# A change to a kernel

A Trainium2 kernel in raw Bass. Each change is traced through the code before it is run; then its result is given, and at the end why.

## The inputs

From the reference program:

~~~python
D_MODEL = 1024
BATCH = 1
SEQ = 512
DEPTH = 1
DEC_BATCH = 8
DEC_SEQ = 1
PAST_LEN = 2048
PAGE_SIZE = 128
N_META = 16
GLA_HEADS = 4
GLA_DK = 64
GLA_DV = 128
GLA_LOWRANK = 16
GLA_GATE_TAU = 16.0
GLA_CHUNK = 64
SWA_HEADS = 8
SWA_KV_HEADS = 2
SWA_HEAD_DIM = 64
SWA_GROUP = SWA_HEADS // SWA_KV_HEADS
WINDOW = 128
SWA_BLOCK = 128
NUM_BUCKETS = 32
MAX_DISTANCE = 128
N_EXPERTS = 32
TOP_K = 4
D_FF = 1024
SWIGLU_ALPHA = 1.702
SWIGLU_LIMIT = 7.0
MOE_BLOCK = 128
RMS_EPS = 1e-6
GLA_QK = GLA_HEADS * GLA_DK
GLA_V = GLA_HEADS * GLA_DV
SWA_Q = SWA_HEADS * SWA_HEAD_DIM
SWA_KV = SWA_KV_HEADS * SWA_HEAD_DIM
MIX_WIDTH = GLA_V + SWA_Q
IN_SIZES = (GLA_QK, GLA_QK, GLA_V, GLA_V, GLA_LOWRANK, SWA_Q, SWA_KV, SWA_KV)
D_IN = GLA_QK * 2 + GLA_V * 2 + GLA_LOWRANK + SWA_Q + SWA_KV * 2
kernel_name = "hymba_gla_swa_sink_moe_step"
_drawn_inputs = setup_inputs
def setup_inputs(seed: int = 0) -> dict:
    key = jax.random.key(seed)
    ks = iter(jax.random.split(key, 32))
    f32 = jnp.float32
    def nrm(shape, scale=1.0):
        return jax.random.normal(next(ks), shape, f32) * scale
    def gain(shape):
        return 1.0 + nrm(shape, 0.1)
    return {
        "x_prompt": nrm((BATCH, SEQ, D_MODEL)),
        "x_sample": nrm((DEC_BATCH, DEC_SEQ, D_MODEL)),
        "state_gla": nrm((DEPTH, DEC_BATCH, GLA_HEADS, GLA_DK, GLA_DV)),
        "cache_swa_k": nrm((DEPTH, DEC_BATCH, WINDOW, SWA_KV_HEADS, SWA_HEAD_DIM)),
        "cache_swa_v": nrm((DEPTH, DEC_BATCH, WINDOW, SWA_KV_HEADS, SWA_HEAD_DIM)),
        "meta_tokens": nrm((N_META, D_MODEL)),
        "rel_bias_table": nrm((NUM_BUCKETS, SWA_HEADS), 0.5),
        "g_mix": gain((DEPTH, D_MODEL)),
        "w_in": nrm((DEPTH, D_MODEL, D_IN), D_MODEL ** -0.5),
        "w_a_up": nrm((DEPTH, GLA_LOWRANK, GLA_QK), GLA_LOWRANK ** -0.5),
        "b_a": nrm((DEPTH, GLA_QK), 0.1),
        "g_gla_out": gain((DEPTH, GLA_DV)),
        "g_swa_out": gain((DEPTH, SWA_Q)),
        "attn_sinks": nrm((DEPTH, SWA_HEADS), 0.5),
        "w_out": nrm((DEPTH, MIX_WIDTH, D_MODEL), MIX_WIDTH ** -0.5),
        "g_ffn": gain((DEPTH, D_MODEL)),
        "w_router": nrm((DEPTH, D_MODEL, N_EXPERTS), D_MODEL ** -0.5),
        "b_router": nrm((DEPTH, N_EXPERTS), 0.01),
        "w_up": nrm((DEPTH, N_EXPERTS, D_MODEL, 2 * D_FF), D_MODEL ** -0.5),
        "b_up": nrm((DEPTH, N_EXPERTS, 2 * D_FF), 0.01),
        "w_down": nrm((DEPTH, N_EXPERTS, D_FF, D_MODEL), D_FF ** -0.5),
        "b_down": nrm((DEPTH, N_EXPERTS, D_MODEL), 0.01),
        "g_final": gain((D_MODEL,)),
    }
def setup_inputs(seed=0):
    import zlib
    import numpy as np
    out = dict(_drawn_inputs(seed))
    spreads = {}
    factors = {'attn_sinks': 8.0, 'b_up': 8.0, 'b_down': 8.0}
    for name, (base, spread) in spreads.items():
        noise = np.random.default_rng([zlib.crc32(name.encode()), seed]).standard_normal(out[name].shape)
        drawn = base * np.exp(spread * noise) if base else spread * noise
        out[name] = jnp.asarray(drawn.astype(out[name].dtype))
    for name, factor in factors.items():
        out[name] = (out[name] * factor).astype(out[name].dtype)
    return out
~~~

## The kernel

This version passes the check below. Parts that the changes do not touch are left out, as marked.

~~~python
import math
from contextlib import ExitStack
import concourse.bass as bass
from concourse import mybir
F32 = mybir.dt.float32
F32R = mybir.dt.float32r
BF16 = mybir.dt.bfloat16
I32 = mybir.dt.int32
U32 = mybir.dt.uint32
ALU = mybir.AluOpType
ACT = mybir.ActivationFunctionType
AX = mybir.AxisListType.X
P = 128
D = 1024
KT = D // P
SEQ, META, NS = 512, 16, 8
SMALL = META + NS
PT = SEQ // P
NTILE = PT + 1
T = SMALL + SEQ
HALF = T // 2
TOK = SEQ + NS
GH, DK, DV, LOWRANK, CHUNK = 4, 64, 128, 16, 64
QH, KVH, HD, WIN = 8, 2, 64, 128
NE, TOPK, FF = 32, 4, 1024
# ... lines 26 to 35 left out
SUB = 64
MAXBLK = NE + TOK * TOPK // SUB
BLKS = MAXBLK + 3
EXTRA = (TOK - 1) // SUB
FAR = 65536.0
UNIT = 2048
UPU, DNU = 8, 4
UPB = UPU + DNU
HF = D // 2
SQRT_HD = HD ** -0.5
NVEC = 2 * KT + 2
SLOT = [9, 11, 10, 5, 6, 0, 1, 2, 3, 4, 7, 8]
def moe_layer(nc, x_prompt, x_sample, state_gla, cache_k, cache_v, meta, bias_tab, g_mix, w_in, w_a_up, b_a,
# ... lines 49 to 57 left out
    with ExitStack() as ctx:
        def sem(name):
            return ctx.enter_context(nc.semaphore(name))
        base = (nc.sbuf_base + 31) // 32 * 32
        room = (nc.sbuf_usable_end - base) // 32 * 32
        ctx.enter_context(nc.sbuf_tensor("arena", [P, (room - 64) // 4], F32))
        class Region:
            def __init__(self, start, end):
                self.at, self.end = start, end
            def __call__(self, name, shape, dt=F32):
                n = math.prod(shape[1:]) * (2 if dt == BF16 else 4)
                t = nc.alloc_sbuf_tensor_at(name, list(shape), dt, offset=base + self.at)
                self.at += (n + 31) // 32 * 32
                assert self.at <= self.end, (name, self.at, self.end)
                return t
        RAW0, SPL0 = 0, UPB * UNIT * 4
        WORK0 = SPL0 + 8 * UNIT * 4
        KEEP0 = WORK0 + 9 * D * 4
        END = room - 64
# ... lines 77 to 93 stand in the diff
        far_half = keep("far_half", [P, 1])
        row_idx = keep("row_idx", [P, 1], I32)
        out_idx = keep("out_idx", [P, 1], I32)
        out_idx_all = keep("out_idx_all", [P, BLKS], I32)
        R = Region(RAW0, SPL0)
        raw = R("raw", [P, UPB, UNIT])
        R = Region(SPL0, SPL0 + KT * T * 4)
# ... lines 101 to 108 left out
        R = Region(SPL0 + KT * T * 4, WORK0 - 4 * D)
# ... lines 110 to 131 left out
        R = Region(RAW0, SPL0)
# ... lines 133 to 139 left out
        R = Region(SPL0, KEEP0)
# ... lines 141 to 151 left out
        B = Region(gla0 + 3 * 2 * T * 4, R.at)
        skew_src = B("skew_src", [P, QH, 3 * P])
        ks_rows = R("ks_rows", [P, NTILE, 2, P])
        gv0 = R.at
        v_gate = R("v_gate", [P, NTILE, 2, GH * DV])
# ... lines 157 to 163 stand in the diff
        gaT = R("gaT", [P, T])
        m_keep = R("m_keep", [P, NTILE, NE], BF16)
        vecT = R("vecT", [P, NVEC])
# ... lines 167 to 175 left out
        before = R("before", [P, P], BF16)
        ones_b = R("ones_b", [P, P], BF16)
# ... lines 178 to 241 left out
        zT = nc.alloc_sbuf_tensor_at("zT", [P, 2, T], F32, offset=base + gla0 + 6 * 2 * T * 4)
        z_l = nc.alloc_sbuf_tensor_at("z_l", [P, 2, T], F32, offset=base + gla0 + 3 * 2 * T * 4)
        scan_keep = nc.alloc_sbuf_tensor_at("scan_keep", [P, T], F32, offset=base + gla0 + 4 * 2 * T * 4)
# ... lines 245 to 256 stand in the diff
        colp_psum, colp_copied = sem("colp_psum"), sem("colp_copied")
        rowp_psum, gv_copied, sig_made, sv_copied, gate_made = (
            sem("rowp_psum"), sem("gv_copied"), sem("sig_made"), sem("sv_copied"), sem("gate_made"))
        soft_ready, decay_ready, exps_ready, gla_ready = sem("soft_ready"), sem("decay_ready"), sem("exps_ready"), sem("gla_ready")
        rowsT_psum, rowsT_copied, kv_psum, state_made = sem("rowsT_psum"), sem("rowsT_copied"), sem("kv_psum"), sem("state_made")
        a_psum, a_masked, o_psum, o_copied = sem("a_psum"), sem("a_masked"), sem("o_psum"), sem("o_copied")
        diags_made, outer_psum, s_state_made = sem("diags_made"), sem("outer_psum"), sem("s_state_made")
        ksT_psum, ksT_copied, s_score_psum, s_shifted, s_exp, s_probs = (
            sem("ksT_psum"), sem("ksT_copied"), sem("s_score_psum"), sem("s_shifted"), sem("s_exp"), sem("s_probs"))
        s_pT_psum, s_pT_copied, s_pv_psum, s_o_copied = sem("s_pT_psum"), sem("s_pT_copied"), sem("s_pv_psum"), sem("s_o_copied")
        score_psum, max_ready, exp_done, pT_psum, pT_copied, pv_psum, pv_copied = (
            sem("score_psum"), sem("max_ready"), sem("exp_done"), sem("pT_psum"), sem("pT_copied"), sem("pv_psum"), sem("pv_copied"))
        m_var, m_root, mix_ready, mixT_psum, mixT_ready, out_psum, small_made = (
            sem("m_var"), sem("m_root"), sem("mix_ready"), sem("mixT_psum"), sem("mixT_ready"), sem("out_psum"), sem("small_made"))
        x2_var, x2_root, h2_ready, h2_stored = sem("x2_var"), sem("x2_root"), sem("h2_ready"), sem("h2_stored")
        h2T_psum, h2T_ready, part_psum, part_copied, lg_psum, top_ready, gate_exp, routed = (
            sem("h2T_psum"), sem("h2T_ready"), sem("part_psum"), sem("part_copied"), sem("lg_psum"), sem("top_ready"), sem("gate_exp"), sem("routed"))
        pos_psum, over_made, over_psum, table_made = sem("pos_psum"), sem("over_made"), sem("over_psum"), sem("table_made")
# ... lines 275 to 289 stand in the diff
        t_loaded, t_diags, t_pairs = [sem(f"t_loaded{t}") for t in range(NTILE)], sem("t_diags"), sem("t_pairs")
        t_rest_loaded, T_REST = ld_x, 32
        ld_gfinal, t_summed, t_root, t_y, t_stored = sem("ld_gfinal"), sem("t_summed"), sem("t_root"), sem("t_y"), sem("t_stored")
        dve_own, act_own, pool_own = sem("dve_own"), sem("act_own"), sem("pool_own")
# ... lines 294 to 297 left out
        COLP = ([("ga", w_a_cols, 0), ("sk", w_a_cols, SK - GA), ("z0", None, 0), ("z1", None, P)]
# ... lines 299 to 307 left out
        class Own:
            def __init__(self, eng, s, start=0):
                self.eng, self.s, self.start, self.n = eng, s, start, 0
            def step(self, ins):
                ins.then_inc(self.s, 1)
                self.n += 1
                return ins
            def settle(self):
                self.eng.wait_ge(self.s, self.start + self.n)
# ... lines 317 to 323 stand in the diff
        def block_count(e):
            return e.value_load(NB_ROW, min_val=NE, max_val=MAXBLK)
        def scattered_blocks(e):
            return e.value_load(blk_row[0:1, 2 * BLKS + 1:2 * BLKS + 2], min_val=NE - 1, max_val=MAXBLK - 1)
        def sent_blocks(e):
            return e.value_load(blk_row[0:1, 2 * BLKS + 2:2 * BLKS + 3], min_val=NE - 2, max_val=MAXBLK - 2)
        def expert(e, b):
            if isinstance(b, int) and b == 0:
                return 0
            at = slice(b, b + 1) if isinstance(b, int) else bass.ds(b, 1)
            return e.value_load(blk_row[0:1, at], min_val=0, max_val=NE - 1)
        def is_new(e, b):
            at = slice(BLKS + b, BLKS + b + 1) if isinstance(b, int) else bass.ds(b + BLKS, 1)
            return e.value_load(blk_row[0:1, at], min_val=0, max_val=1)
        def column(b):
            return slice(b, b + 1) if isinstance(b, int) else bass.ds(b, 1)
# ... lines 340 to 345 stand in the diff
            own = Own(pool, pool_own)
            made = Own(pool, consts)
            pool.memset(ident[:], 0.0).then_inc(pool_own, 1)
# ... lines 349 to 353 left out
            made.do(pool.affine_select(out=ident[:], in_=ident[:], compare_op=ALU.not_equal, fill=1.0, base=0,
                               pattern=[[-1, P]], channel_multiplier=1))
            pool.memset(w_a_sb[:], 0.0).then_inc(w_a_cleared, 1)
            pool.memset(b_col[:], 0.0).then_inc(w_a_cleared, 1)
            pool.memset(skew_src[:, :, 0:P], MASKED).then_inc(flanks, 1)
            pool.memset(skew_src[:, :, 2 * P:3 * P], MASKED).then_inc(flanks, 1)
            made.do(pool.affine_select(out=before[:], in_=before[:], compare_op=ALU.is_gt, fill=0.0, base=0,
                               pattern=[[1, P]], channel_multiplier=-1))
            own.do(pool.affine_select(out=same_chunk[:], in_=same_chunk[:], compare_op=ALU.is_ge, fill=0.0, base=0,
                                      pattern=[[1, P]], channel_multiplier=-1))
            made.do(pool.memset(same_chunk[0:CHUNK, CHUNK:P], 0.0))
            made.do(pool.affine_select(out=row_ok[:], in_=row_ok[:], compare_op=ALU.is_ge, fill=0.0, base=-META,
                               pattern=[[0, 1]], channel_multiplier=1))
            made.do(pool.memset(ones_b[:], 1.0))
            made.do(pool.memset(ones_f[:], 1.0))
            made.do(pool.iota(slots_row[:], pattern=[[1, P]], base=0, channel_multiplier=0,
# ... lines 370 to 379 stand in the diff
                first = SEQ - META if t == 0 else P * (t - 1)
                made.do(pool.iota(slot_cols[:, t, 0:1], pattern=[[0, 1]], base=0, channel_multiplier=2,
                          allow_small_or_imprecise_dtypes=True))
                made.do(pool.memset(slot_cols[:, t, 1:2], 2.0 * first))
                made.do(pool.iota(slot_cols[:, t, 4:5], pattern=[[0, 1]], base=0, channel_multiplier=2 * TOPK,
                          allow_small_or_imprecise_dtypes=True))
                made.do(pool.memset(slot_cols[:, t, 5:6], 2.0 * TOPK * first))
            made.do(pool.memset(slot_cols[:, :, 2:4], 0.0))
            made.do(pool.memset(slot_cols[:, :, 2:3], -FAR))
            made.do(pool.memset(slot_cols[:, :, 7:8], -FAR))
            made.do(pool.memset(slot_rank[:], 0.0))
# ... lines 391 to 397 stand in the diff
            pool.memset(scan_keep[:, META:SMALL], 0.0).then_inc(scan_set, 1)
            pool.memset(scan_keep[:, SMALL:T:CHUNK], 0.0).then_inc(scan_set, 1)
            pool.wait_ge(rowp_psum, NROWP)
            made.do(pool.memset(zeros[:], 0.0))
# ... lines 402 to 405 left out
            pool.sem_inc(y_free, 1)
# ... lines 407 to 409 left out
            def gather(b):
# ... lines 411 to 418 left out
                pool.sem_inc(rows_asked, 1)
# ... lines 420 to 434 left out
            nb = block_count(pool)
# ... lines 436 to 438 left out
            last = scattered_blocks(pool)
            with pool.Fori(2, last) as b:
                gather(b + 2)
                pool.wait_ge(scattered, 16 * b - 16)
                pool.sem_inc(y_free, 1)
                scatter(b - 1, out_idx, y_rows)
            last = scattered_blocks(pool)
# ... lines 446 to 448 left out
            pool.sem_inc(y_free, 1)
        @block.sync
        def _(sp):
            def load_up(e, j, cond):
                src = w_up[0, column(e)].rearrange("a (p c) n -> c p (a n)", c=UPU)[j]
                if cond is None:
                    sp.dma_start(raw[:, SLOT[j], :], src).then_inc(landed[j], 16)
                else:
                    sp.sem_inc(weights_asked, 1)
                    sp.dma_start(raw[:, SLOT[j], :], src, cond=cond).then_inc(landed[j], 16)
            def load_down(e, j, cond):
                src = w_down[0, column(e)].rearrange("a (p c r) n -> c p (a r n)", c=DNU, r=2)[j]
                if cond is None:
                    sp.dma_start(raw[:, SLOT[UPU + j], :], src).then_inc(landed[UPU + j], 16)
                else:
                    sp.sem_inc(weights_asked, 1)
                    sp.dma_start(raw[:, SLOT[UPU + j], :], src, cond=cond).then_inc(landed[UPU + j], 16)
            sp.dma_start(x_sb[0:META, 0, :], meta).then_inc(ld_x[0], 16)
            sp.dma_start(x_sb[META:SMALL, 0, :], x_sample.rearrange("b s d -> (b s) d")).then_inc(ld_x[0], 16)
            for i in range(PT):
# ... lines 469 to 477 stand in the diff
                for j0, j1 in ((0, WIN - 16), (WIN - 16, WIN - 1)):
                    sp.dma_start(dst[j0:j1, :, :], src[0, :, j0 + 1:j1 + 1].rearrange("b j g d -> j b (g d)")).then_inc(ld_sample, 16)
# ... lines 480 to 541 left out
            nb = block_count(sp)
# ... lines 543 to 580 left out
            for t, (n, first_row, token) in enumerate(parts):
                dst = y_s.rearrange("b s d -> (b s) d") if t == 0 else y_p[0, token:token + n, :]
# ... lines 583 to 586 left out
        def _(act):
            own = Own(act, act_own)
            with nc.allow_non_contiguous_dma(reason="columns of small tables"):
                act.dma_start(tab_sb[:], bias_tab).then_inc(ld_tables, 16)
                act.dma_start(hot_sb[:], bucket_hot).then_inc(ld_tables, 16)
                act.dma_start(vec_rows[0:KT, :], g_mix[0].rearrange("(k p) -> k p", p=P)).then_inc(ld_gmix, 16)
                act.dma_start(vec_rows[KT:KT + GH, :], g_gla[0:1, :].to_broadcast([GH, P])).then_inc(ld_gmix, 16)
                act.dma_start(vec_rows[KT + GH:2 * KT, :], g_swa[0].rearrange("(k p) -> k p", p=P)).then_inc(ld_gmix, 16)
                act.dma_start(vec_rows[2 * KT:NVEC, :], b_a[0].rearrange("(k p) -> k p", p=P)).then_inc(ld_gmix, 16)
# ... lines 596 to 606 left out
            act.sem_inc(skew_filled, 1)
            act.wait_ge(w_a_cleared, 2)
            with nc.allow_non_contiguous_dma(reason="columns of small tables"):
                for i in range(4):
                    act.dma_start(w_a_sb[32 * i:32 * i + LOWRANK, :], w_a_up[0]).then_inc(ld_small, 16)
                act.dma_start(b_col[0:NE, :], b_router[0].rearrange("(p a) -> p a", a=1)).then_inc(ld_small, 16)
                act.dma_start(sink_col[:], sinks[0].rearrange("(p a) -> p a", a=1)).then_inc(ld_small, 16)
# ... lines 614 to 619 stand in the diff
                half = slice(HALF * (n % 2), HALF * (n % 2) + HALF)
                src = ps[:, n % 4, 0:HALF]
# ... lines 622 to 629 left out
                dst, func, kw = {
# ... lines 631 to 636 left out
                act.activation(dst, src, func, **kw).then_inc(colp_copied, 1)
# ... lines 638 to 643 left out
            act.activation(z_l[:], z_l[:], ACT.Ln, bias=1.0).then_inc(soft_ready, 1)
# ... lines 645 to 650 left out
            def roots(t):
                r = rows[t]
# ... lines 653 to 659 stand in the diff
                own.step(act.activation(gate[0:SMALL, 0, half], ps[QUAD[2 + i], 4, 0:256], ACT.Copy))
            own.step(act.activation(sv[0:SMALL, 0, :], ps[0:SMALL, 5, 0:P], ACT.Copy))
            for i in range(2):
                half = slice(GH * DV // 2 * i, GH * DV // 2 * (i + 1))
                own.step(act.activation(sig_small[:, half], ps[QUAD[2 + i], 4, 0:256], ACT.Sigmoid))
            own.settle()
            act.sem_inc(gv_copied, 1)
            act.sem_inc(sig_made, 1)
            act.sem_inc(sv_copied, 1)
# ... lines 669 to 719 left out
            def finish(t):
# ... lines 721 to 726 left out
                act.wait_ge(ld_small, LOADED_SMALL)
                act.activation(lg_parts[:, 0:r], ps[:, 7, 0:r], ACT.Identity, bias=b_col[:]).then_inc(part_copied, 1)
# ... lines 729 to 731 left out
            for t in range(NTILE):
# ... lines 733 to 740 left out
                    move_pT(t + 1)
                if t < PT:
# ... lines 743 to 748 stand in the diff
                act.activation(x_hold[:], x_rows[:], ACT.Copy).then_inc(x_held, 1)
            def sigmoid(b):
                act.wait_ge(g_ready, b + 1)
                act.activation(act_s[:], act_g[:], ACT.Sigmoid, scale=ALPHA).then_inc(sigm_ready, 1)
            def y_out(b):
                act.wait_ge(dn_used, DNU * b + 3 * DNU)
                act.wait_ge(y_free, b + 1)
                act.activation(y_rows[:], ps[:, 2, :], ACT.Copy).then_inc(y_ready, 1)
            act.sem_inc(y_ready, 1)
            for b, dst in ((0, xT_first), (1, xT)):
                for a in range(2):
                    act.wait_ge(x0_psum, 2 * b + a + 1)
                    for h in range(2):
                        act.activation(dst[SUB * h:SUB * h + SUB, 4 * a:4 * a + 4], turned(a, h), ACT.Copy).then_inc(xT_ready, 4)
            act.sem_inc(x_held, 1)
            sigmoid(0)
# ... lines 765 to 772 stand in the diff
            act.activation(t_hitT_ahead[:, 0:4, :], ps[:, 3, :].rearrange("p (t q) -> p t q", t=4), ACT.Copy).then_inc(hitT_copied, 1)
            act.activation(t_hitT_ahead[:, 4, :], ps[:, 4, 0:P], ACT.Copy).then_inc(hitT_copied, 1)
# ... lines 775 to 777 left out
            act.wait_ge(hitT_psum, 3)
            act.activation(t_hitT[:, 0:4, :], ps[:, 3, :].rearrange("p (t q) -> p t q", t=4), ACT.Copy).then_inc(hitT_copied, 1)
            act.activation(t_hitT[:, 4, :], ps[:, 4, 0:P], ACT.Copy).then_inc(hitT_copied, 1)
            act.activation(small_hitT[:], ps[:, 4, P:P + SMALL], ACT.Copy).then_inc(hitT_copied, 1)
            act.wait_ge(dn_used, DNU * nb + 2 * DNU)
            act.activation(y_last[:], ps[:, 2, :], ACT.Copy).then_inc(hitT_copied, 1)
            for t in range(NTILE):
# ... lines 785 to 787 left out
                act.activation(t_stat[0:r, t, 1:2], t_stat[0:r, t, 0:1], ACT.Sqrt, scale=1.0 / D, bias=t_eps[0:r, :]).then_inc(t_root, 1)
        @block.vector
        def _(dve):
            own = Own(dve, dve_own)
            step, settle, do = own.step, own.settle, own.do
# ... lines 793 to 816 left out
            dve.wait_ge(vec_psum, 1)
            do(dve.tensor_copy(vecT[:], ps[:, 3, 0:NVEC]))
            dve.sem_inc(vec_ready, 1)
# ... lines 820 to 823 left out
            x_inverse(3)
            take_hT(1)
# ... lines 826 to 840 stand in the diff
            for r in range(2):
                step(dve.tensor_tensor_scan(decay[:, r, :], scan_keep[:], z_l[:, r, :], 0.0, ALU.mult, ALU.add))
            settle()
            for r in range(2):
                step(dve.tensor_tensor(ks[:, r, 0:META], decay[:, r, META - 1:META].to_broadcast([P, META]),
# ... lines 846 to 851 left out
            dve.sem_inc(decay_ready, 1)
# ... lines 853 to 857 left out
            dve.sem_inc(gla_ready, 1)
# ... lines 859 to 863 left out
            dve.wait_ge(consts, NCONST)
# ... lines 865 to 887 left out
            def take_states(p):
                dve.wait_ge(kv_psum, p + 1)
                for c in ((0,) if p == 0 else (2 * p - 1, 2 * p)):
                    src = ps[:, state_bank(c), 0:256].rearrange("p (r v) -> p r v", r=2)
# ... lines 892 to 902 left out
            for b in range(NS):
                dve.wait_ge(outer_psum, b // 2 + 1)
                for r in range(2):
                    src = ps[:, b // 2, 256 * (b % 2) + P * r:256 * (b % 2) + P * r + P]
# ... lines 907 to 931 left out
            def take_gla(t):
                r = rows[t]
                bank = 2 if t else 0
                dst = mix if t else mix_small
# ... lines 936 to 971 left out
            def gla_variance(t):
                r = rows[t]
                scratch = a_gla[0:r].rearrange("p h q -> p (h q)") if t else var_small[:]
                src = mix if t else mix_small
# ... lines 976 to 978 left out
            def variances(t):
                r = rows[t]
                scratch = a_gla[0:r].rearrange("p h q -> p (h q)") if t else var_small[:]
                src = mix if t else mix_small
# ... lines 983 to 1094 left out
            def compare(at):
                everywhere = [P, NTILE, 2, SUB]
                dve.tensor_tensor(hit[:], slots_row[:, 1:SUB + 1].unsqueeze(1).unsqueeze(1).to_broadcast(everywhere),
                                  at.unsqueeze(3).to_broadcast(everywhere),
                                  ALU.is_equal).then_inc(hit_ready, 1)
# ... lines 1100 to 1109 left out
            def indices(o, b):
                dve.wait_ge(list_psum, b + 1)
                if not (isinstance(b, int) and b == 0):
                    dve.wait_ge(gathered, 16 * b)
                o.do(dve.tensor_reduce(found[:], ps[:, 5, 0:8].rearrange("p (a c) -> p a c", a=2), AX, ALU.add))
# ... lines 1115 to 1131 stand in the diff
            all_many = rank_many[:, NE - 1:NE]
            step(dve.tensor_scalar(blk_count[:], blk_count[:], 1.0, None, ALU.add))
            step(dve.tensor_scalar(weight[:, 0:1], all_many, -1.0, NE + 1.0, ALU.mult, ALU.add))
# ... lines 1135 to 1148 left out
            dve.sem_inc(order_made, 1)
# ... lines 1150 to 1159 left out
            settle()
            do(dve.tensor_reduce(blk_cols[:, 0:3], one_hot[:, 0:3, :], AX, ALU.add))
            do(dve.tensor_scalar(blk_cols[:, 2:3], blk_cols[:, 2:3], pidx[:], -float(SUB), ALU.subtract, ALU.mult))
            for i in range(3):
                step(dve.tensor_scalar(blk_diag[:, i, :], ident[0:BLKS, 0:BLKS], blk_cols[0:BLKS, i:i + 1], None, ALU.mult))
# ... lines 1165 to 1171 stand in the diff
            for i in (1, 2):
                step(dve.tensor_scalar(blk_row[0:1, 2 * BLKS + i:2 * BLKS + i + 1], blk_cols[0:1, 3:4], -float(i), None, ALU.add))
            settle()
            dve.sem_inc(table_made, 1)
            dve.sem_inc(mixer_left, 1)
            dve.wait_ge(mixer_left, 4)
            dve.wait_ge(slots_cleared, CLEARED)
# ... lines 1179 to 1187 stand in the diff
                dve.tensor_scalar(act_l[:], ps[:, 1, :], LIMIT, -LIMIT, ALU.min, ALU.max).then_inc(up_read, 1)
            def swiglu(o, b):
                dve.wait_ge(up_read, b + 1)
# ... lines 1191 to 1200 left out
            def turn_x(b, part):
                early = 6
                first, last = ((0, early), (early, UPU))[part]
                dve.wait_ge(x_held, b)
                dve.wait_ge(up_used, UPU * b + (last - UPU))
# ... lines 1206 to 1211 left out
            def gate_hits(o, b):
# ... lines 1213 to 1218 left out
                o.step(dve.tensor_tensor(t_hit[:], slots_row[:, 1:SUB + 1].unsqueeze(1).unsqueeze(1).to_broadcast([P, NTILE, 2, SUB]),
                                         t_shift[:].unsqueeze(2).unsqueeze(2).to_broadcast([P, NTILE, 2, SUB]), ALU.is_equal))
                o.do(dve.tensor_tensor(t_rank[:], t_rank[:], gates[:], ALU.mult))
                o.do(dve.tensor_reduce(t_gate[:], t_rank[:], AX, ALU.add))
                dve.tensor_tensor(t_hit[:], t_hit[:], t_gate[:].unsqueeze(2).unsqueeze(2).to_broadcast([P, NTILE, 2, SUB]),
                                  ALU.mult).then_inc(hits_made, 1)
# ... lines 1225 to 1236 stand in the diff
            swiglu(own, 0)
            before_loop = own.n
            last = scattered_blocks(dve)
            with dve.Fori(1, last) as b:
                STEPS = 5
# ... lines 1242 to 1265 stand in the diff
            dve.wait_ge(aT_ready, 8 * last)
# ... lines 1267 to 1280 stand in the diff
            def last_norm(t):
                r = rows[t]
                dve.wait_ge(t_root, t + 1)
# ... lines 1284 to 1296 left out
            def add_products(t):
# ... lines 1298 to 1301 left out
                dve.sem_inc(t_summed, 1)
# ... lines 1303 to 1317 left out
        def _(pe):
            mm = nc.tensor.matmul
# ... lines 1320 to 1340 left out
            def column_product(n):
                name, w, c0 = COLP[n // 2]
# ... lines 1343 to 1420 left out
            for b in range(NS):
                for h in range(GH):
                    part, pair = head(h)
                    at = 256 * (b % 2) + DV * pair
# ... lines 1425 to 1468 left out
            def score(t):
# ... lines 1470 to 1476 left out
                for h in (0, 4, 1, 5, 2, 6, 3, 7):
# ... lines 1478 to 1480 left out
                    dst = ps[:, h // 2, 256 * (h % 2):256 * (h % 2) + 256]
# ... lines 1482 to 1497 left out
            def gla(t):
# ... lines 1499 to 1504 left out
                for pair in range(2):
                    for h in (2 * pair, 2 * pair + 1):
                        mm(ps[:, 2 + h % 2, o_at(h)], a_gla[:, h, :], gv[:, t, DV * h:DV * h + DV], start=True, stop=False,
                           skip_group_check=True)
# ... lines 1509 to 1514 left out
            def attend(t):
                def turn(g):
                    for part in range(2):
                        q = 4 * (t - 1) + 2 * g + part
                        c0, n = (P - META, META) if t == 1 and part == 0 else (P * part, P)
# ... lines 1520 to 1524 left out
                def weigh(g):
                    pe.wait_ge(pT_copied, 4 * (t - 1) + 2 * g + 2)
                    n = META if t == 1 else P
                    for i in range(4):
                        dst = ps[:, g, P * i:P * i + P]
# ... lines 1530 to 1541 left out
            def mix_out(t):
                r = rows[t]
                src = mix if t else mix_small
# ... lines 1545 to 1619 left out
            for t in range(NTILE + 1):
                dst = ps[:, 0, NE * t:NE * t + NE]
                for i in range(t):
                    ins = mm(dst, ones_b[:], m_keep[:, i, :], start=(i == 0), stop=(i == NTILE - 1))
# ... lines 1624 to 1634 stand in the diff
                    for c in range(4):
# ... lines 1636 to 1647 stand in the diff
                pe.wait_ge(over_made, 1)
                mm(ps[:, 1, 0:3 * BLKS], ones_f[:], blk_diag[:].rearrange("p a b -> p (a b)"), start=True, stop=True).then_inc(over_psum, 1)
            def up_unit(b, j, rows_in, banks):
                pe.wait_ge(landed[j], 16 * b + 16)
                for bank in range(2):
# ... lines 1653 to 1683 stand in the diff
                    for r in range(2):
# ... lines 1685 to 1698 stand in the diff
                    r = rows[t]
                    ins = pe.transpose(ps[:, 3 + t // 4, P * (t % 4):P * (t % 4) + r], t_hit[0:r, t].rearrange("p a s -> p (a s)"),
                                       ident[0:r, 0:r])
                ins.then_inc(hitT_psum, 1)
# ... lines 1703 to 1705 left out
            pe.sem_inc(dn_used, 2 * DNU)
            table()
            first_up()
            pe.wait_ge(table_made, 1)
            nb = block_count(pe)
            with pe.Fori(1, nb) as b:
                up(b)
                down(b - 1, aT)
            def rows_ahead(t):
                r = rows[t]
# ... lines 1716 to 1722 stand in the diff
                r = rows[t]
                pe.wait_ge(t_rest_loaded[t], T_REST)
                for n in range(2):
                    for k in range(2):
                        ins = mm(ps[0:r, pair_bank(t) + n, :], t_diag[0:r, t, k, 0:r], slot_pair(t, 1)[0:r, k, 512 * n:512 * n + 512],
# ... lines 1728 to 1743 left out
            pe.wait_ge(hitT_copied, 6)
            rows_ahead(1)
            pe.wait_ge(t_diags, 2 * (NTILE - FIRST_SHARED))
            pe.wait_ge(hitT_copied, 7)
# ... lines 1748 to 1789 left out
~~~

## The check

Each version is built for the chip and then run in the instruction-level simulator with its race detector on. The run must end, and the outputs must be finite and agree with the reference within bounds. A version can fail by a data race, a semaphore race, a deadlock, NaN or inf, wrong values, a read of memory that it has not written, or a refusal by the build. The simulator fills memory that was never written with NaN and refuses most reads of bytes that still belong to an earlier tile. The race detector takes semaphore waits and drains, with what follows from them, as order. Queue order serves between TensorE's matmuls and transposes, except in the row-tile case below; on another engine it does not order a compute instruction's write after an earlier compute instruction's read, whatever the distance. It also counts as data races, when nothing orders them, two engines on one PSUM bank and 32-partition quadrant, reads included; two matmuls from different row tiles of one tiling mode into one bank and quadrant; and two Pool instructions in which different Q7 cores both read or both write the same 16 partitions, the cores being counted from each operand's start partition. A wait on an engine's compute instruction covers its earlier compute instructions. Most reads of SBUF or PSUM bytes last written under another tensor's name are refused, padding included.

## Change 1, to the kernel above

~~~diff
--- before.py
+++ after.py
@@ -77,17 +77,14 @@
         keep = Region(KEEP0, END)
         ident = keep("ident", [P, P])
         slots_row = keep("slots_row", [P, P])
-        bias_parts = keep("bias_parts", [P, 3 * D], BF16)
+        up_rows = keep("up_rows", [P, 2, HF])
+        down_rows = keep("down_rows", [P, HF])
         pos_table = keep("pos_table", [P, NTILE, NE])
         slot_rank = keep("slot_rank", [P, NTILE, NE], BF16)
         gates = keep("gates", [P, NTILE, TOPK])
-        blk_expert = keep("blk_expert", [P, BLKS])
         blk_start = keep("blk_start", [P, BLKS])
         blk_row = keep("blk_row", [1, 2 * BLKS + 3], I32)
-        expert_of_row = keep("expert_of_row", [P, 1])
         hit = keep("hit", [P, NTILE, 2, SUB], BF16)
-        sel_up = keep("sel_up", [P, SUB], BF16)
-        sel_dn = keep("sel_dn", [P, SUB], BF16)
         shifted = keep("shifted", [P, NTILE])
         slot_cols = keep("slot_cols", [P, NTILE, 8], BF16)
         found = keep("found", [P, 2])
@@ -157,7 +154,6 @@
         gv, gate = v_gate[:, :, 0, :], v_gate[:, :, 1, :]
         t_x2 = [v_gate[:, t].rearrange("p a n -> p (a n)") for t in range(NTILE)]
         assert gv0 > WORK0 - 4 * D
-        b_stage = Region(gv0, R.at)("b_stage", [3 * NE, 3 * D])
         sv = R("sv", [P, NTILE, KVH * HD])
         states = R("states", [P, NS, 2, DV])
         w_a_sb = R("w_a_sb", [P, GH * DK])
@@ -245,12 +241,12 @@
         ps = ctx.enter_context(nc.psum_tensor("ps", [P, 8, 512], F32))
         ld_x = [sem(f"ld_x{t}") for t in range(NTILE)]
         ld_win = [sem(f"ld_win_{c}") for c in "abcd"]
-        ld_tables, ld_gmix, ld_small, ld_biases = sem("ld_tables"), sem("ld_gmix"), sem("ld_small"), sem("ld_biases")
+        ld_tables, ld_gmix, ld_small = sem("ld_tables"), sem("ld_gmix"), sem("ld_small")
         ld_wout, ld_sample, ld_new_rows, ld_attn = sem("ld_wout"), sem("ld_sample"), sem("ld_new_rows"), sem("ld_attn")
         ld_xr, skew_written, skew_read, o_moved = sem("ld_xr"), sem("skew_written"), sem("skew_read"), sem("o_moved")
         outputs, caches_stored, small_out = sem("outputs"), sem("caches_stored"), sem("small_out")
         vec_psum, vec_ready, w_a_cleared = sem("vec_psum"), sem("vec_ready"), sem("w_a_cleared")
-        consts, flanks, parts_made, scan_set = sem("consts"), sem("flanks"), sem("parts_made"), sem("scan_set")
+        consts, flanks, scan_set = sem("consts"), sem("flanks"), sem("scan_set")
         x_var, x_root, x_rstd, hn_ready = sem("x_var"), sem("x_root"), sem("x_rstd"), sem("hn_ready")
         hT_psum, hT_ready = sem("hT_psum"), sem("hT_ready")
         skew_psum, skew_filled = sem("skew_psum"), sem("skew_filled")
@@ -275,15 +271,16 @@
         order_made, order_psum = sem("order_made"), sem("order_psum")
         mixer_left = sem("mixer_left")
         slots_cleared, CLEARED = ld_tables, 3 * 16
-        hits_made, hitT_psum, hitT_copied = parts_made, vec_psum, vec_ready
+        hits_made, hitT_psum, hitT_copied = sem("hits_made"), vec_psum, vec_ready
         landed = [sem(f"landed{j}") for j in range(UPB)]
         rows_asked, weights_asked = sem("rows_asked"), sem("weights_asked")
         up_used, dn_used = sem("up_used"), sem("dn_used")
         hit_ready, list_psum, idx_ready, gathered = sem("hit_ready"), sem("list_psum"), sem("idx_ready"), sem("gathered")
         out_idx_ready, y_free, x_held = sem("out_idx_ready"), sem("y_free"), sem("x_held")
         xT_ready, x0_psum = sem("xT_ready"), sem("x0_psum")
-        sel_up_ready, sel_dn_ready, up_bias_done, dn_bias_done = (
-            sem("sel_up_ready"), sem("sel_dn_ready"), sem("up_bias_done"), sem("dn_bias_done"))
+        ld_up_rows, ld_down_rows = sem("ld_up_rows"), sem("ld_down_rows")
+        rows_seen, banks_written, up_seeded, down_seeded = (
+            sem("rows_seen"), sem("banks_written"), sem("up_seeded"), sem("down_seeded"))
         g_ready, up_read, sigm_ready, a_ready = sem("g_ready"), sem("up_read"), sem("sigm_ready"), sem("a_ready")
         aT_ready = sem("aT_ready")
         y_ready, scattered = sem("y_ready"), sem("scattered")
@@ -317,7 +314,7 @@
             def do(self, ins):
                 self.step(ins)
                 self.settle()
-        NCONST = 20 + 4 * NTILE
+        NCONST = 16 + 4 * NTILE
         def pair_bank(t):
             return (0, 4, 6, 2, 0)[t]
         NB_ROW = blk_row[0:1, 2 * BLKS:2 * BLKS + 1]
@@ -340,6 +337,7 @@
         FIRST_BANKS, TURN_BANKS = (7, 4), (3, 6)
         def turned(a, h):
             return ps[0:SUB, TURN_BANKS[a], :].rearrange("p (c h s) -> p h c s", c=4, h=2)[:, h]
+        ROWS_LANDED = 2 * 16
         block = ctx.enter_context(nc.Block())
         @block.gpsimd
         def _(pool):
@@ -370,10 +368,6 @@
                       allow_small_or_imprecise_dtypes=True))
             made.do(pool.iota(pidx[:], pattern=[[0, 1]], base=0, channel_multiplier=1,
                       allow_small_or_imprecise_dtypes=True))
-            for j in range(3):
-                made.do(pool.iota(expert_of_row[NE * j:NE * j + NE, :], pattern=[[0, 1]], base=0, channel_multiplier=1,
-                          allow_small_or_imprecise_dtypes=True))
-            made.do(pool.memset(expert_of_row[3 * NE:P, :], -1.0))
             made.do(pool.memset(m_keep[:], 0.0))
             assert made.n == NCONST - 4 * NTILE - 7
             for t in range(NTILE):
@@ -391,7 +385,8 @@
             made.do(pool.memset(far_half[0:SUB, :], FAR))
             made.do(pool.memset(far_half[SUB:P, :], FAR + 1.0))
             made.do(pool.memset(gates[:], 0.0))
-            own.do(pool.memset(bias_parts[3 * NE:P, :], 0.0))
+            pool.memset(up_rows[:], 0.0).then_inc(w_a_cleared, 1)
+            pool.memset(down_rows[:], 0.0).then_inc(w_a_cleared, 1)
             pool.wait_ge(skew_written, 16)
             own.do(pool.memset(scan_keep[:], 1.0))
             pool.memset(scan_keep[:, 0:1], 0.0).then_inc(scan_set, 1)
@@ -469,9 +464,6 @@
                 sp.dma_start(x_sb[:, 1 + i, :], x_prompt[0, P * i:P * i + P, :]).then_inc(ld_x[1 + i], 16)
             for c, (dst, c0, c1) in enumerate(((w_a_cols, GA, SV), (w_b_cols, 0, GV), (w_c_cols, GV, GA), (w_d_cols, SV, DIN))):
                 sp.dma_start(dst[:], w_in[0, :, c0:c1].rearrange("(k p) n -> p k n", p=P)).then_inc(ld_win[c], 16)
-            for j in range(3):
-                sp.dma_start(b_stage[NE * j:NE * j + NE, 0:2 * FF], b_up[0]).then_inc(ld_biases, 16)
-                sp.dma_start(b_stage[NE * j:NE * j + NE, 2 * FF:3 * FF], b_down[0]).then_inc(ld_biases, 16)
             sp.dma_start(states[:], state_gla[0].rearrange("b (r h) k v -> (h k) b r v", h=2)).then_inc(ld_sample, 16)
             sp.wait_ge(hT_psum, 2 * NTILE)
             for src, dst in ((cache_k, k_s), (cache_v, v_s)):
@@ -614,6 +606,10 @@
                 act.dma_start(sink_bc[:], sinks[0:1, :].to_broadcast([P, QH])).then_inc(ld_small, 16)
             act.wait_ge(flanks, 2)
             act.dma_start(skew_dram, skew_src[:, :, :]).then_inc(skew_written, 16)
+            act.wait_ge(w_a_cleared, 4)
+            for d in range(2):
+                act.dma_start(up_rows[32 * d:P:2 * 32], b_up[0, 0:1].rearrange("e (a i n) -> i (e a) n", a=2, i=2)).then_inc(ld_up_rows, 16)
+                act.dma_start(down_rows[32 * d:P:2 * 32], b_down[0, 0:1].rearrange("e (i n) -> i (e n)", i=2)).then_inc(ld_down_rows, 16)
             act.wait_ge(vec_ready, 1)
             def copy_colp(n):
                 name = COLP[n // 2][0]
@@ -653,7 +649,6 @@
                 act.wait_ge(m_var, t + 1)
                 act.activation(norm[0:r, 8:13], norm[0:r, 0:5], ACT.Sqrt).then_inc(m_root, 1)
             act.wait_ge(rowp_psum, 2)
-            act.wait_ge(parts_made, 1)
             for i in range(2):
                 half = slice(GH * DV // 2 * i, GH * DV // 2 * (i + 1))
                 own.step(act.activation(gv[0:SMALL, 0, half], ps[QUAD[i], 4, 0:256], ACT.Copy))
@@ -743,6 +738,18 @@
                     roots(t + 1)
                 finish(t)
             act.drain().then_inc(mixer_left, 1)
+            def load_up_rows(b):
+                if not (isinstance(b, int) and b == 0):
+                    act.wait_ge(up_seeded, b)
+                src = b_up[0, column(expert(act, b))].rearrange("e (a i n) -> i (e a) n", a=2, i=2)
+                for d in range(2):
+                    act.dma_start(up_rows[32 * d:P:2 * 32], src).then_inc(ld_up_rows, 16)
+            def load_down_rows(b):
+                if not (isinstance(b, int) and b == 0):
+                    act.wait_ge(down_seeded, b)
+                src = b_down[0, column(expert(act, b))].rearrange("e (i n) -> i (e n)", i=2)
+                for d in range(2):
+                    act.dma_start(down_rows[32 * d:P:2 * 32], src).then_inc(ld_down_rows, 16)
             def hold(b):
                 act.wait_ge(gathered, 16 * b + 16)
                 act.wait_ge(xT_ready, 16 * b)
@@ -765,8 +772,11 @@
             hold(2)
             act.wait_ge(table_made, 1)
             nb = block_count(act)
+            load_up_rows(1)
             with act.Fori(1, nb) as b:
+                load_up_rows(b + 1)
                 sigmoid(b)
+                load_down_rows(b)
                 hold(b + 2)
                 y_out(b - 1)
             act.wait_ge(hitT_psum, 2)
@@ -826,15 +836,6 @@
             x_inverse(4)
             for t in range(2, NTILE):
                 take_hT(t)
-            dve.wait_ge(ld_biases, 6 * 16)
-            do(dve.tensor_copy(bias_parts[0:3 * NE, :], b_stage[:]))
-            do(dve.tensor_tensor(b_stage[:], b_stage[:], bias_parts[0:3 * NE, :], ALU.subtract))
-            for j in (1, 2):
-                step(dve.tensor_copy(bias_parts[NE * j:NE * j + NE, :], b_stage[NE * j:NE * j + NE, :]))
-            settle()
-            two = slice(2 * NE, 3 * NE)
-            do(dve.tensor_tensor(b_stage[two, :], b_stage[two, :], bias_parts[two, :], ALU.subtract))
-            dve.tensor_copy(bias_parts[two, :], b_stage[two, :]).then_inc(parts_made, 1)
             dve.wait_ge(soft_ready, 1)
             do(dve.scalar_tensor_tensor(z_l[:], zT[:], 0.0, z_l[:], ALU.min, ALU.subtract))
             dve.wait_ge(scan_set, 3)
@@ -1115,17 +1116,29 @@
                 dve.tensor_scalar(row_idx[:], found[:, 0:1], far_half[:], None, ALU.add).then_inc(idx_ready, 1)
                 o.step(dve.tensor_scalar(out_idx_all[:, column(b)], found[:, 1:2], far_half[:], None, ALU.add))
                 o.settle()
+            FIRST_LANE = [0] * 32
+            def seed_up(b, banks):
+                dve.wait_ge(ld_up_rows, ROWS_LANDED * b + ROWS_LANDED)
+                dve.sem_inc(rows_seen, 1)
+                dve.stream_shuffle(ps[:, banks[0], :], up_rows[:, 0], FIRST_LANE)
+                dve.stream_shuffle(ps[:, banks[1], :], up_rows[:, 1], FIRST_LANE).then_inc(up_seeded, 1)
+            def seed_down(b):
+                dve.wait_ge(ld_down_rows, ROWS_LANDED * b + ROWS_LANDED)
+                dve.wait_ge(y_ready, b + 1)
+                dve.sem_inc(rows_seen, 1)
+                dve.stream_shuffle(ps[:, 2, :], down_rows[:], FIRST_LANE).then_inc(down_seeded, 1)
             dve.wait_ge(pos_psum, 1)
             do(dve.scalar_tensor_tensor(pos_table[:], ps[:, 0, 0:NTILE * NE].rearrange("p (t e) -> p t e", t=NTILE), 1.0,
                                         m_keep[:], ALU.add, ALU.mult))
             find_first(own)
-            dve.tensor_scalar(sel_up[:], expert_of_row[:].to_broadcast([P, SUB]), 0.0, None, ALU.is_equal).then_inc(sel_up_ready, 1)
             count = ps[:, 0, NTILE * NE:(NTILE + 1) * NE]
             for m in range(EXTRA):
                 step(dve.tensor_scalar(over[:, m, :], count, float(SUB * (m + 1)), None, ALU.is_gt))
             step(dve.memset(one_hot[:, 0, :], 1.0))
             settle()
             indices(own, 0)
+            dve.wait_ge(banks_written, 1)
+            seed_up(0, FIRST_BANKS)
             many = over[:, 0, :]
             step(dve.tensor_reduce(blk_count[:], over[:].rearrange("p m e -> p e m"), AX, ALU.add))
             do(dve.tensor_tensor_scan(rank_many[:], one_hot[:, 0, :], many, 0.0, ALU.mult, ALU.add))
@@ -1165,7 +1178,6 @@
             settle()
             dve.sem_inc(over_made, 1)
             dve.wait_ge(over_psum, 1)
-            step(dve.tensor_copy(blk_expert[:], ps[:, 1, 0:BLKS]))
             step(dve.tensor_copy(blk_start[:], ps[:, 1, 2 * BLKS:3 * BLKS]))
             step(dve.tensor_copy(blk_row[0:1, 0:2 * BLKS], ps[0:1, 1, 0:2 * BLKS]))
             step(dve.tensor_copy(blk_row[0:1, 2 * BLKS:2 * BLKS + 1], blk_cols[0:1, 3:4]))
@@ -1179,9 +1191,6 @@
             def pick_outputs(b):
                 dve.wait_ge(y_free, b + 1)
                 dve.tensor_copy(out_idx[:], out_idx_all[:, column(b)]).then_inc(out_idx_ready, 1)
-            def select(dst, b, s):
-                dve.tensor_tensor(dst[:], expert_of_row[:].to_broadcast([P, SUB]), blk_expert[:, column(b)].to_broadcast([P, SUB]),
-                                  ALU.is_equal).then_inc(s, 1)
             def clamp(b):
                 dve.wait_ge(up_used, UPU * b + UPU)
                 dve.tensor_scalar(act_g[:], ps[:, 0, :], LIMIT, None, ALU.min).then_inc(g_ready, 1)
@@ -1225,12 +1234,11 @@
             find_slots(own, 1)
             indices(own, 1)
             find_slots(own, 2)
-            dve.wait_ge(up_bias_done, 1)
-            select(sel_up, 1, sel_up_ready)
-            select(sel_dn, 0, sel_dn_ready)
             dve.sem_inc(up_read, 1)
             indices(own, 2)
             find_slots(own, 3)
+            dve.wait_ge(banks_written, 2)
+            seed_up(1, (0, 1))
             dve.wait_ge(up_used, UPU)
             dve.tensor_scalar(act_g[:], ps[:, FIRST_BANKS[0], :], LIMIT, None, ALU.min).then_inc(g_ready, 1)
             own.do(dve.tensor_scalar(act_l[:], ps[:, FIRST_BANKS[1], :], LIMIT, -LIMIT, ALU.min, ALU.max))
@@ -1242,24 +1250,24 @@
                 o = Own(dve, dve_own, b * STEPS + (before_loop - STEPS))
                 dve.wait_ge(dn_used, DNU * b + DNU)
                 turn_a(b - 1, aT)
+                seed_down(b - 1)
                 indices(o, b + 2)
-                dve.wait_ge(up_bias_done, b + 1)
-                select(sel_up, b + 1, sel_up_ready)
                 find_slots(o, b + 3)
                 turn_x(b + 1, 0)
                 dve.wait_ge(aT_ready, 8 * b)
                 clamp(b)
+                dve.wait_ge(up_read, b + 1)
+                seed_up(b + 1, (0, 1))
                 turn_x(b + 1, 1)
                 swiglu(o, b)
                 pick_outputs(b - 1)
-                dve.wait_ge(dn_bias_done, b)
-                select(sel_dn, b, sel_dn_ready)
                 assert o.n == STEPS, o.n
             last = scattered_blocks(dve)
             nb = block_count(dve)
             own = Own(dve, dve_own, last * STEPS + (before_loop - STEPS))
             dve.wait_ge(dn_used, DNU * last + DNU)
             turn_a(last - 1, aT)
+            seed_down(last - 1)
             dve.sem_inc(xT_ready, 16)
             indices(own, last + 2)
             gate_hits(own, last - 1)
@@ -1267,14 +1275,13 @@
             clamp(last)
             swiglu(own, last)
             pick_outputs(last - 1)
-            dve.wait_ge(dn_bias_done, last)
-            select(sel_dn, last, sel_dn_ready)
             step, do, settle = own.step, own.do, own.settle
             turn_a(nb - 1, aT_last)
             dve.tensor_tensor(small_hit[0:SMALL].rearrange("p (c s k) -> p c s k", s=NS, k=TOPK),
                               ident[0:SMALL, META:SMALL].unsqueeze(1).unsqueeze(3).to_broadcast([SMALL, 4, NS, TOPK]),
                               gates[0:SMALL, 0, :].unsqueeze(1).unsqueeze(1).to_broadcast([SMALL, 4, NS, TOPK]),
                               ALU.mult).then_inc(small_made, 1)
+            seed_down(last)
             dve.wait_ge(hitT_psum, 2)
             gate_hits(own, nb - 1)
             do(dve.memset(t_eps[:], EPS))
@@ -1624,11 +1631,11 @@
                 if t < NTILE:
                     ins = mm(dst, before[:], m_keep[:, t, :], start=(t == 0), stop=True)
             ins.then_inc(pos_psum, 1)
-            def bias(bank, c0, sel):
-                for i in range(2):
-                    ins = mm(ps[SUB * i:SUB * i + SUB, bank, :], sel[:], bias_parts[:, c0 + HF * i:c0 + HF * i + HF], start=True,
-                             stop=False)
-                return ins
+            def mark_written(banks):
+                everywhere = ones_b[:].unsqueeze(1).to_broadcast([P, HF // P, P])
+                for bank in banks:
+                    ins = mm(ps[:, bank, :], ones_b[:], everywhere, start=True, stop=True)
+                ins.then_inc(banks_written, 1)
             def turn_rows(b):
                 pe.wait_ge(gathered, 16 * b + 16)
                 for a in range(2):
@@ -1636,12 +1643,10 @@
                         ins = pe.transpose(ps[0:SUB, TURN_BANKS[a], P * c:P * c + P], x_rows[:, 4 * a + c:HF:UPU], ident[:])
                     ins.then_inc(x0_psum, 1)
             find(0)
+            mark_written(FIRST_BANKS)
             keep_busy(3)
             pe.wait_ge(order_made, 1)
             mm(ps[:, 2, 0:NE], ones_f[0:NE, :], blocks_ahead[:], start=True, stop=True).then_inc(order_psum, 1)
-            pe.wait_ge(sel_up_ready, 1)
-            bias(FIRST_BANKS[0], 0, sel_up)
-            bias(FIRST_BANKS[1], FF, sel_up).then_inc(up_bias_done, 1)
             turn_rows(0)
             pe.drain().then_inc(mixer_left, 1)
             def table():
@@ -1653,31 +1658,31 @@
                     for i in range(2):
                         c = FF * bank + HF * i
                         ins = mm(ps[SUB * i:SUB * i + SUB, banks[bank], :], rows_in[:, j, :],
-                                 raw[:, SLOT[j], c:c + HF], start=False, stop=(j == UPU - 1))
+                                 raw[:, SLOT[j], c:c + HF], start=False, stop=(j == UPU - 1), skip_group_check=True)
                 ins.then_inc(up_used, 1)
             def first_up():
                 for j in range(UPU):
+                    if j == 0:
+                        pe.wait_ge(up_seeded, 1)
                     if j in (0, 4):
                         pe.wait_ge(xT_ready, 8 + 2 * j)
+                    if j == 5:
+                        pe.wait_ge(table_made, 1)
+                        mark_written((0, 1, 2))
                     if j == 7:
                         turn_rows(1)
                     up_unit(0, j, xT_first, FIRST_BANKS)
                     if j in (2, 4):
                         find(j // 2)
             def up(b):
-                pe.wait_ge(sel_up_ready, b + 1)
-                pe.wait_ge(up_read, b)
-                bias(0, 0, sel_up)
-                bias(1, FF, sel_up).then_inc(up_bias_done, 1)
+                pe.wait_ge(up_seeded, b + 1)
                 pe.wait_ge(xT_ready, 16 * b + 16)
                 for j in range(UPU):
                     up_unit(b, j, xT, (0, 1))
                     if j == 3:
                         find(b + 2)
             def down(b, aT, at_last=False):
-                pe.wait_ge(sel_dn_ready, b + 1)
-                pe.wait_ge(y_ready, b + 1)
-                bias(2, 2 * FF, sel_dn).then_inc(dn_bias_done, 1)
+                pe.wait_ge(down_seeded, b + 1)
                 pe.wait_ge(aT_ready, 8 * b + 8)
                 for j in range(DNU):
                     pe.wait_ge(landed[UPU + j], 16 * b + 16)
@@ -1685,14 +1690,14 @@
                         for i in range(2):
                             ins = mm(ps[SUB * i:SUB * i + SUB, 2, :], aT[:, j, r, :],
                                      raw[:, SLOT[UPU + j], D * r + HF * i:D * r + HF * i + HF], start=False,
-                                     stop=(j == DNU - 1 and r == 1))
+                                     stop=(j == DNU - 1 and r == 1), skip_group_check=True)
                     ins.then_inc(dn_used, 1)
                     if at_last and j == 1:
                         rows_ahead(0)
                         rows_ahead(2)
                     if at_last and j == 2:
                         turn_small()
-                        turn_hits(3)
+                        turn_hits(2)
             def turn_hits(told):
                 pe.wait_ge(hits_made, told)
                 for t in range(NTILE):
@@ -1716,7 +1721,7 @@
                 for n in range(2):
                     half = slice(SUB * n, SUB * n + SUB)
                     mm(ps[0:r, pair_bank(t) + n, :], t_hitT_ahead[half, t, 0:r], y_rows[half, :], start=True, stop=False)
-            turn_hits(2)
+            turn_hits(1)
             pe.wait_ge(hitT_copied, 3)
             down(nb - 1, aT_last, True)
             def rest_slots(t):
~~~

### Trace

1. Hunks in order.
- Allocation: `bias_parts`, `blk_expert`, `expert_of_row`, `sel_up`, `sel_dn` and `b_stage` go. `up_rows` [P,2,512] and `down_rows` [P,512] F32 come in `keep`.
- Semaphores: `ld_biases`, `parts_made` and the `sel_*`/`*_bias_done` set go. `ld_up_rows`, `ld_down_rows`, `rows_seen`, `banks_written`, `up_seeded`, `down_seeded` come. `hits_made` becomes its own semaphore.
- `NCONST` 20 to 16; `ROWS_LANDED = 32`.
- Pool: four `expert_of_row` steps go; two memsets increment `w_a_cleared`.
- Sync: six bias loads go.
- ACT: first row loads, then `load_up_rows`/`load_down_rows`; the `parts_made` wait goes.
- DVE: splitting goes; `seed_up` (banks 7,4, then 0,1) and `seed_down` (bank 2) come.
- PE: bias matmuls go; `mark_written` comes; accumulating matmuls get `skip_group_check`; `turn_hits` counts fall by one.

2. Space. Removed: 6144 bytes of `bias_parts`, plus `blk_expert` and three small tensors. Added: 4096 + 2048 = 6144 bytes. The total does not grow.

3. Constants. Three iotas and one memset leave `made`, so 20 - 4 = 16, and `assert made.n == NCONST - 4 * NTILE - 7` keeps its balance. `hits_made` loses the one increment of the bias split. `gate_hits(last-1)` then gives 1 and `gate_hits(nb-1)` gives 2, matching `turn_hits(1)` and `turn_hits(2)`. Both close.

4. Does `act.wait_ge(w_a_cleared, 2)` still cover `w_a_sb` and `b_col`? Pool issues those two increments first, and the two new memsets come later on the same engine. A wait on an engine's compute instruction covers its earlier compute instructions, so value 2 means the first two. `act.wait_ge(w_a_cleared, 4)` then orders the first row loads after the zeroing. Pool issues both memsets before `pool.wait_ge(skew_written, 16)`, and ACT has issued the skew store before its wait, so no cycle there.

5. Removed `act.wait_ge(parts_made, 1)`. It guarded `gv`, which lay over `b_stage`. `b_stage` no longer exists, so that reason is gone with its buffer.

6. Layout of the rows. `up_rows[32 * d:P:2 * 32]` with d=0 is partitions 0 and 64, with d=1 partitions 32 and 96. The source gives i=0 to the first and i=1 to the second, `a` choosing gate or linear half. `FIRST_LANE = [0] * 32` spreads lane 0 of each quadrant, so partitions 0-63 get columns 0-511 and 64-127 get 512-1023. `up_unit` writes `ps[SUB * i:SUB * i + SUB, ...]` from `c = FF * bank + HF * i`: the same split. Lanes other than 0 were zeroed by Pool, so the shuffle reads no unwritten bytes. Its PSUM output is 4 bytes wide, as the Trainium skill's PSUM page demands of VectorE.

7. Does accumulation onto a DVE seed work? The PSUM page says VectorE writes leave `has_written` alone, and a matmul without `first_mm` adds where the bit is set. `mark_written` runs `start=True` over all 512 columns and 128 partitions of each bank, so the bits are set before the seed. `banks_written` 1 and 2 order the seed after it. Printed `start=True` writes between: `find` results are read in bank 5, `turn_rows` uses 3 and 6, `order_psum` bank 2, the table bank 1. Bank 1 is remarked only after `pe.wait_ge(table_made, 1)`, which follows DVE's settled reads. `keep_busy(3)` is left out, so its bank cannot be stated. The seed arithmetic closes on the printed lines.

8. First trip for bank 7/4. ACT issues two up-row loads early: `ld_up_rows` reaches 32. DVE `seed_up(0, FIRST_BANKS)` waits `ROWS_LANDED * 0 + ROWS_LANDED` = 32, met; `up_seeded` becomes 1. PE j=0 waits `up_seeded` 1, met. At j=5 PE waits `table_made` 1; DVE reaches that increment needing `order_psum` and `over_psum`, both issued by PE before `first_up`. So `mark_written((0, 1, 2))` runs and `banks_written` becomes 2.

9. DVE after the table, in order: `find_slots(own, 1)`, `indices(own, 1)`, `find_slots(own, 2)`, `indices(own, 2)`, `find_slots(own, 3)`, `dve.wait_ge(banks_written, 2)`, `seed_up(1, (0, 1))`, `dve.wait_ge(up_used, UPU)`, then `act_g` with `.then_inc(g_ready, 1)`. PE's `find(1)` at j=2 and `find(2)` at j=4 feed the two `indices`, and step 8 feeds `banks_written`. What does `seed_up(1, ...)` need? `dve.wait_ge(ld_up_rows, ROWS_LANDED * b + ROWS_LANDED)` with b=1 is 64.

10. Who brings `ld_up_rows` from 32 to 64? The semaphore is new in this change, and its increments are two: the early pair of loads (32 in all) and `load_up_rows`. The first call is `load_up_rows(1)`. On ACT the printed order is `act.sem_inc(x_held, 1)`, `sigmoid(0)`, `hold(2)`, `act.wait_ge(table_made, 1)`, `nb = block_count(act)`, `load_up_rows(1)`.

11. Can ACT get past `sigmoid(0)`? It begins `act.wait_ge(g_ready, b + 1)`, that is `g_ready` >= 1. The printed increments of `g_ready` are the `act_g` instruction of step 9 and those in `clamp(b)`, which run later still. The DVE instruction sits behind `seed_up(1, (0, 1))`. So DVE waits for `ld_up_rows` 64, held by ACT; ACT waits for `g_ready` 1, held by DVE. Could an unseen early increment of `g_ready` help? It would let `sigmoid(b)` run one block ahead of `clamp(b)` throughout, against the design of `b + 1`; the hunk from `find_slots(own, 1)` to `swiglu(own, 0)` prints none.

12. Does queue reordering free it? Each engine's stream takes its own waits in program order, and the DMA of `load_up_rows(1)` is issued by ACT after the wait. PE runs units 5 to 7 and then stops in `up(1)` on `up_seeded` 2; Pool and Sync cannot increment either semaphore. The cycle stands on every schedule.

13. The later loop, briefly. At b=1, `load_up_rows(2)` precedes `sigmoid(1)`, and `load_up_rows` waits `up_seeded` 2, given by `seed_up(1)`. A middle trip b asks rows b+1 before it waits for `g_ready` b+1, which DVE gives by `clamp(b)` before `seed_up(b + 1)`. The loop has the order that the prologue lacks. For the down rows, `seed_down(0)` uses the early load, and `load_down_rows(b)` waits `down_seeded` b from `seed_down(b - 1)`; the last `seed_down(last)` waits 32*last + 32, loaded in trip b=last with `nb - 1` the last trip. These close.

14. Weighing. The broadcast moving operand of `mark_written`, `[P, 4, P]` against a `[P, 512]` output, has matching element counts; a refusal by the builder remains a small doubt. No data race or wrong count shows on the printed lines before block 0's activation. The cycle of steps 9 to 11 does not depend on timing or data: DVE holds `g_ready` behind row load 1, while ACT holds row load 1 behind `g_ready`. The forecast is a deadlock just after the first expert block's up products.

Verdict before the run: it deadlocks (chance of passing: 4 in 100).

### Result

The version deadlocked.

~~~text
DeadlockException: Deadlock detected!
simulate(): machine quiescent with 6 timeline(s) still parked — deadlock:
  Core 0: DVE waits for ACT, ACT waits for DVE.
  The program has branches, so an instruction said to be still to come may never run.
  Core 0: DVE is stuck at I-2305 (EventSemaphore, just before kernel.py:1123): ld_up_rows (Sem228) is 32 and must be >= 64. ACT I-1355 (DMACopy, kernel.py:746) would add 16, but comes 10 instructions after I-1327, where ACT is stuck; 3 more instructions would add to it.
  Core 0: ACT is stuck at I-1327 (Activation, kernel.py:759): g_ready (Sem234) is 0 and must be >= 1. DVE I-2309 (TensorScalarPtr, kernel.py:1243) would add 1, but comes 3 instructions after I-2305, where DVE is stuck; 2 more instructions would add to it.
  Core 0: PE is stuck at I-4408 (FusedRegOps, just before kernel.py:1660): up_seeded (Sem232) is 1 and must be >= 2. DVE I-2307 (StreamShuffle, kernel.py:1124) would add 1, but comes 2 instructions after I-2305, where DVE is stuck; 1 more instruction would add to it.
  Core 0: PL is stuck at I-317 (EventSemaphore, just before kernel.py:415): idx_ready (Sem221) is 3 and must be >= 4. DVE I-2369 (TensorScalarPtr, kernel.py:1116) would add 1, but comes 31 instructions after I-2305, where DVE is stuck; 1 more instruction would add to it.
  Core 0: SP is stuck at I-679 (EventSemaphore, just before kernel.py:453): up_used (Sem217) is 8 and must be >= 9. PE I-4128 (Matmult, kernel.py:1660) would add 1, but comes 5 instructions after I-4408, where PE is stuck; 7 more instructions would add to it.
~~~

## Trying a fix

Steps 9 to 11 found this: DVE I-2305 holds `ld_up_rows` at 32 against 64 while ACT I-1327 holds `g_ready` at 0 against 1. `load_up_rows(1)` must precede `sigmoid(0)`, together with the `table_made` wait that it needs for `blk_row`.

~~~diff
--- before.py
+++ after.py
@@ -769,9 +769,9 @@
                         act.activation(dst[SUB * h:SUB * h + SUB, 4 * a:4 * a + 4], turned(a, h), ACT.Copy).then_inc(xT_ready, 4)
             act.sem_inc(x_held, 1)
-            sigmoid(0)
-            hold(2)
             act.wait_ge(table_made, 1)
             nb = block_count(act)
             load_up_rows(1)
+            sigmoid(0)
+            hold(2)
             with act.Fori(1, nb) as b:
                 load_up_rows(b + 1)
~~~

`load_up_rows(1)` needs `up_seeded` 1 and `table_made` 1. DVE gives both before it waits for 64, and PE's `turn_rows(1)`, which ACT already awaited, follows `table_made`. So 32 + 32 reaches 64 and no new cycle forms. The wait on `up_seeded` still protects `up_rows`. The remaining risk is a later fault that the deadlock hid: likely candidates are the bank of the left-out `keep_busy(3)` and the loop's tail, whose printed counts close. Chance of passing: 77 in 100.

The patched version failed with a semaphore race.

~~~text
SemaphoreRace: The program ends on core 0 but no engine of the core is ordered after these semaphore increments. Wait for each on core 0 before the program ends (a plain Pool drain also waits for Pool's own DMAs):
  semaphore $228 ld_up_rows: Activation (I-1382) (incremented it to 1488), Activation (I-1383) (incremented it to 1504)
~~~

### A second try, on top of the first

The first try's fault is gone: the program now reaches its end, and a fault that the deadlock hid shows. ACT's two increments to 1488 and 1504 belong to the last pair of row loads. The early pair, `load_up_rows(1)` and `load_up_rows(b + 1)` for b up to `nb - 1` make `nb + 1` pairs, so 1504 is 32 * 47 and `nb` is 46. `seed_up` stops at block `nb - 1`, whose wait is for 32 * 46 = 1472, and nothing waits for the pair of block `nb`. The change's `load_up_rows(b + 1)` in `act.Fori(1, nb)` set it off. The down rows close: `seed_down(last)` waits for 32 * nb, all that are loaded. A repair has to wait for the full count on one engine; ACT after its loop holds `nb` and needs no new branch.

~~~diff
--- before.py
+++ after.py
@@ -780,4 +780,5 @@
                 hold(b + 2)
                 y_out(b - 1)
+            act.wait_ge(ld_up_rows, ROWS_LANDED * nb + ROWS_LANDED)
             act.wait_ge(hitT_psum, 2)
             act.activation(t_hitT_ahead[:, 0:4, :], ps[:, 3, :].rearrange("p (t q) -> p t q", t=4), ACT.Copy).then_inc(hitT_copied, 1)
~~~

The wait asks for 32 * 46 + 32 = 1504, exactly the final count, so both increments are ordered before the end. The last pair waits only for `up_seeded` `nb`, which DVE's last loop trip gives, so no cycle forms. The register form matches ACT's later `DNU * nb` wait. The message lists no other semaphore. The remaining risk is in the values, which no result has yet confirmed, since the bank of `keep_busy(3)` is left out. Chance of passing: 88 in 100.

The patched version passed the check.

The last run confirms both patches together; the patched version was not run on a chip. The first try's "must precede `sigmoid(0)`" is too strong: `seed_up(1, (0, 1))` could instead follow DVE's `g_ready` increment. The added wait cures the unfinished load rather than quieting the check, but keeps the load that no seed uses. ACT's closing copies now wait for it. DVE, after `seed_down(last)`, could hold the wait instead. The second try's "A repair has to wait for the full count" is too strong as well: if the loop did not issue the pair for block `nb`, the last `seed_up` would wait for every pair that remains.

## Why change 1 failed

The deciding rule comes from the code and the messages: a wait holds back everything later in its engine's stream. Before the change DVE made the selector, with `select(sel_up, 1, sel_up_ready)`, and PE multiplied it by `bias_parts`, which was filled from loads that Sync issued. So no bias row needed before `g_ready` came from a load that ACT issues after `sigmoid(0)`.

The second fault has its rule in the second message: every DMA's semaphore increment needs an engine ordered after it before the program ends. The load for a block that is never seeded had none.

A chip would hang on the cycle too: the Trainium skill's page on hangs names unsatisfiable semaphore waits as a cause. The chip was not run.

The trace in hindsight. The forecast was right. Steps 9 to 11 decided it, and they hold.

Step 13 passes over one thing: `load_up_rows(b + 1)` in the trip b = nb - 1 loads rows for block nb, which no `seed_up` takes. Its check of the last trip covers the down rows alone. The first try's run stopped on exactly this load, once the deadlock was gone, and the patched version waits for it.

Step 7 leaves the `keep_busy(3)` bank open because its lines are not printed; the patched version's agreement with the reference settles the seeding in the simulator. Step 14's doubt about the `mark_written` operand is settled, since the program built and PE got past it.

To carry over. When a prefetch load is added for a loop, trace the prologue as well: check that the engine issuing the load for block 1 does not first wait on a semaphore that the consumer raises only after using that load. Trace the last trip too: a load that runs one block ahead, if it is issued at all, needs a wait (for Pool's own DMAs a plain Pool drain serves too) even when no block uses it.
